# A change to a kernel

A Trainium2 kernel in raw Bass. Each change is traced through the code before it is run; then its result is given, and at the end why.

## The inputs

From the reference program:

~~~python
D_MODEL = 1024
BATCH = 1
SEQ = 256
DEPTH = 2
HEAD_DIM = 64
ROPE_THETA = 10000.0
NORM_EPS = 1e-6
GMLP_GROUPS = 4
GMLP_WIDTH = GMLP_GROUPS * HEAD_DIM
GMLP_CHUNK = 128
DIL_CONFIGS = ((128, 1), (512, 4), (2048, 16))
DIL_HEADS_PER_GROUP = 4
DIL_HEADS = DIL_HEADS_PER_GROUP * len(DIL_CONFIGS)
DIL_WIDTH = DIL_HEADS * HEAD_DIM
DIL_OUT_WIDTH = DIL_HEADS_PER_GROUP * HEAD_DIM
EVEN_IN = 2 * GMLP_WIDTH + 3 * DIL_WIDTH
EVEN_OUT = GMLP_WIDTH + DIL_OUT_WIDTH
MOBA_HEADS = 12
MOBA_WIDTH = MOBA_HEADS * HEAD_DIM
MOBA_BLOCK = 256
MOBA_TOPK = 3
MOBA_Q_CHUNK = 16
CONV_WIDTH = 256
CONV_TAPS = 3
ODD_IN = 3 * MOBA_WIDTH + 3 * CONV_WIDTH
ODD_OUT = MOBA_WIDTH + CONV_WIDTH
D_FF = 2816
N_EXPERTS = 8
TOP_K = 2
D_FF_EXPERT = 3584
N_EVEN = (DEPTH + 1) // 2
N_ODD = DEPTH // 2
kernel_name = "hybrid_gmlp_dilated_moba_shortconv_moe"
_drawn_inputs = setup_inputs
def setup_inputs(seed: int = 0) -> dict:
    key = jax.random.key(seed)
    ks = jax.random.split(key, 22)
    def nrm(k, shape, scale):
        return jax.random.normal(k, shape, jnp.float32) * scale
    def gain(k, shape):
        return 1.0 + 0.02 * jax.random.normal(k, shape, jnp.float32)
    ne, no = N_EVEN, N_ODD
    return {
        'x': nrm(ks[0], (BATCH, SEQ, D_MODEL), 1.0),
        'norm_mix': gain(ks[1], (DEPTH, D_MODEL)),
        'norm_ffn': gain(ks[2], (DEPTH, D_MODEL)),
        'w_in_ab': nrm(ks[3], (ne, D_MODEL, EVEN_IN), D_MODEL ** -0.5),
        'gmlp_v_gain': gain(ks[4], (ne, GMLP_WIDTH)),
        'gmlp_ws': nrm(ks[5], (ne, GMLP_GROUPS, GMLP_CHUNK, GMLP_CHUNK), GMLP_CHUNK ** -0.5),
        'gmlp_bs': 1.0 + 0.1 * jax.random.normal(ks[6], (ne, GMLP_GROUPS, GMLP_CHUNK), jnp.float32),
        'dil_q_gain': gain(ks[7], (ne, HEAD_DIM)),
        'dil_k_gain': gain(ks[8], (ne, HEAD_DIM)),
        'w_out_ab': nrm(ks[9], (ne, EVEN_OUT, D_MODEL), EVEN_OUT ** -0.5),
        'ffn_w_gate': nrm(ks[10], (ne, D_MODEL, D_FF), D_MODEL ** -0.5),
        'ffn_w_up': nrm(ks[11], (ne, D_MODEL, D_FF), D_MODEL ** -0.5),
        'ffn_w_down': nrm(ks[12], (ne, D_FF, D_MODEL), D_FF ** -0.5),
        'w_in_cd': nrm(ks[13], (no, D_MODEL, ODD_IN), D_MODEL ** -0.5),
        'moba_q_gain': gain(ks[14], (no, HEAD_DIM)),
        'moba_k_gain': gain(ks[15], (no, HEAD_DIM)),
        'conv_w': nrm(ks[16], (no, CONV_TAPS, CONV_WIDTH), CONV_TAPS ** -0.5),
        'w_out_cd': nrm(ks[17], (no, ODD_OUT, D_MODEL), ODD_OUT ** -0.5),
        'router_w': nrm(ks[18], (no, D_MODEL, N_EXPERTS), D_MODEL ** -0.5),
        'moe_w_gate': nrm(ks[19], (no, N_EXPERTS, D_MODEL, D_FF_EXPERT), D_MODEL ** -0.5),
        'moe_w_up': nrm(ks[20], (no, N_EXPERTS, D_MODEL, D_FF_EXPERT), D_MODEL ** -0.5),
        'moe_w_down': nrm(ks[21], (no, N_EXPERTS, D_FF_EXPERT, D_MODEL), D_FF_EXPERT ** -0.5),
    }
def setup_inputs(seed=0):
    import zlib
    import numpy as np
    out = dict(_drawn_inputs(seed))
    spreads = {}
    factors = {'gmlp_v_gain': 3.596,
     'dil_q_gain': 3.278,
     'dil_k_gain': 4.932,
     'moba_q_gain': 8.0,
     'moba_k_gain': 8.0}
    for name, (base, spread) in spreads.items():
        noise = np.random.default_rng([zlib.crc32(name.encode()), seed]).standard_normal(out[name].shape)
        drawn = base * np.exp(spread * noise) if base else spread * noise
        out[name] = __import__('jax').numpy.asarray(drawn.astype(out[name].dtype))
    for name, factor in factors.items():
        out[name] = (out[name] * factor).astype(out[name].dtype)
    return out
~~~

## The kernel

This version passes the check below. Parts that the changes do not touch are left out, as marked.

~~~python
from contextlib import ExitStack
import numpy as np
import concourse.bass as bass
from concourse import mybir
F32 = mybir.dt.float32
F32R = mybir.dt.float32r
BF16 = mybir.dt.bfloat16
I32 = mybir.dt.int32
ACT = mybir.ActivationFunctionType
ALU = mybir.AluOpType
AX = mybir.AxisListType
P = 128
SEQ, D = 256, 1024
TT = SEQ // P
KD = D // P
# ... lines 16 to 24 left out
NE = 8
# ... lines 26 to 30 left out
UNIT = 1024
SPLITS = 4
SLAB = 512
SLABS = FE // SLAB
JOB_TILES = 3 * SLABS
JOB_UNITS = JOB_TILES * TILE // UNIT
JOBS_MAX = NE + 3
JCOLS = JOBS_MAX + 1
# ... lines 39 to 45 stand in the diff
R_ROWS = R_CONV + 6
B_DQ, B_DK, B_MQ, B_MK, B_GV = 0, 64, 128, 192, 256
def constant_tables():
    c = np.zeros((P, C_COLS), np.float32)
    p = np.arange(P)
    c[:, C_ID:C_ID + P] = np.eye(P)
    c[:, C_IOTA:C_IOTA + P] = np.arange(P)[None, :]
    c[:, C_UP:C_UP + P] = p[:, None] < p[None, :]
    c[:, C_ONE:C_ONE + P] = 1.0
    inv = (1.0 / (np.float32(10000.0) ** (np.arange(0, HD, 2, dtype=np.float32) / HD))).astype(np.float32)
    ang = np.arange(SEQ, dtype=np.float32)[:, None] * inv[None, :]
    cos, sin = np.cos(ang).astype(np.float32), np.sin(ang).astype(np.float32)
    for t in range(TT):
        rows = slice(t * P, t * P + P)
        c[:, C_COS + t * HD:C_COS + (t + 1) * HD] = np.concatenate([cos[rows], cos[rows]], 1)
# ... lines 61 to 66 stand in the diff
        q = (t * P + p)[:, None]
        k = np.arange(keys)[None, :]
        for g, (window, dil) in enumerate(((128, 1), (512, 4), (2048, 16))):
            seen = (k <= q) & ((q - k) % dil == 0) & ((q - k) // dil <= window // dil)
            m[:, base + g * keys:base + (g + 1) * keys] = np.where(seen, 0.0, NEG)
    m[:, M_CAUSAL + P:M_CAUSAL + 2 * P] = np.where(p[None, :] <= p[:, None], 0.0, NEG)
    return c, m
def weight_stream(w_in_ab, w_out_ab, ffn_g, ffn_u, ffn_d, w_in_cd, w_out_cd):
# ... lines 75 to 89 left out
    units += by_rows(tile(w_out_ab, 0, 4, 0, D))
    first["ffn"] = len(units)
    widths = [min(SLAB, FF - c) for c in range(0, FF, SLAB)]
    for s in range(len(widths) + 1):
# ... lines 94 to 98 left out
        if s >= 1:
            units += by_rows(tile(ffn_d, (s - 1) * SLAB, widths[s - 1] // P, 0, D))
# ... lines 101 to 107 left out
    last = by_rows(tile(w_out_cd, 4 * P, 4, 0, D))
    units += last[2:] + last[:2] + by_rows(tile(w_out_cd, 0, 4, 0, D))
    first["moe"] = len(units)
    return tiles, units, first, widths
def decoder_trunk(nc, x, norm_mix, norm_ffn, w_in_ab, gmlp_v_gain, gmlp_ws, gmlp_bs, dil_q_gain, dil_k_gain,
# ... lines 113 to 121 left out
    with ExitStack() as ctx:
        base = (nc.sbuf_base + 31) // 32 * 32
        place = [base]
        def at(name, shape, dt, offset):
            return nc.alloc_sbuf_tensor_at(name, [P, *shape], dt, offset=offset)
        def keep(name, shape, dt=F32):
            size = int(np.prod(shape)) * (2 if dt == BF16 else 4)
            t = at(name, shape, dt, place[0])
            place[0] += (size + 31) // 32 * 32
            return t
        raw = keep("raw_ring", [RING, TILE])
        wh = keep("w_hi", [SPLITS, UNIT], F32R)
        wl = keep("w_lo", [SPLITS, UNIT], F32R)
        xres = keep("x_residual", [TT, D])
        cst = keep("const", [C_COLS])
        colpar = keep("col_params", [48])
        router = keep("router", [KD, NE])
# ... lines 139 to 145 stand in the diff
        ws_t = keep("gmlp_wT", [GG, P])
        R0 = place[0]
        act_hi = at("act_hi", [KD, SEQ], F32R, R0)
        act_lo = at("act_lo", [KD, SEQ], F32R, R0 + 8192)
        R1 = R0 + 16384
        end = R1 + 25600
        assert end <= nc.sbuf_usable_end, (end, nc.sbuf_usable_end)
        par_rows = at("par_rows", [P], F32, R1 + 8192)
        row_src = at("row_src", [512], F32, R1 + 8192 + 512)
        ws_in = at("gmlp_ws_in", [GG, P], F32, R1 + 8192 + 512 + 2048)
        xs = at("x_scaled", [TT, D], F32, R1)
        pqk = at("p_qk", [TT, 2 * QW], F32, R1)
        pv = at("p_v", [TT, QW], F32, R1 + 12288)
        uv = at("p_uv", [TT, 2 * GW], F32, R1 + 18432)
        tmp = at("rope_tmp", [2, QW // 2], F32, R1 + 22528)
        qT = at("qT", [6, SEQ], F32, R0)
        kT = at("kT", [6, SEQ], F32, R0 + 6144)
        cat_ab = at("cat_ab", [TT, 512], F32, R0 + 12288)
        cat_c = [at("cat_c0", [QW], F32, R1 + 22528), at("cat_c1", [QW], F32, R1 + 19456)]
        probs = at("probs", [2, 768], F32, R1)
        probs_t = at("probs_T", [2, 768], F32, R1 + 6144)
        conv_z = at("conv_z", [2, SEQ], F32, R1 + 18432)
        conv_y = at("conv_y", [2, SEQ], F32, R0 + 12288)
        conv_b = at("conv_b", [2, SEQ], F32, R0 - 2048)
        fh_hi = at("ffn_h_hi", [2, 4, SEQ], F32R, R1)
        fh_lo = at("ffn_h_lo", [2, 4, SEQ], F32R, R1 + 8192)
        fsg = at("ffn_silu", [2, SEQ], F32, R1 + 16384)
        fh = at("ffn_h", [2, SEQ], F32, R1 + 18432)
        xg_hi = at("xg_hi", [KD, P], F32R, R0)
        xg_lo = at("xg_lo", [KD, P], F32R, R0 + 4096)
        msg = at("moe_silu", [2, SLAB], F32, R0 + 8192)
        mh = at("moe_h", [2, SLAB], F32, R0 + 12288)
# ... lines 178 to 190 stand in the diff
            return ctx.enter_context(nc.semaphore(name))
        slot_loaded = [sem(f"slot_loaded{i}") for i in range(RING)]
        first_part_loaded = sem("first_part_loaded")
        x_loaded, const_loaded, par_loaded = sem("x_loaded"), sem("const_loaded"), sem("par_loaded")
        rows_loaded, ws_loaded, router_loaded = sem("rows_loaded"), sem("ws_loaded"), sem("router_loaded")
        hi_ready, lo_ready, unit_used = sem("hi_ready"), sem("lo_ready"), sem("unit_used")
        dve_chain, act_chain, pool_chain = sem("dve_chain"), sem("act_chain"), sem("pool_chain")
        setup_pe, ws_masked, wsT_ready = sem("setup_pe"), sem("ws_masked"), sem("wsT_ready")
        col_ready, row_ready, rope_ready = sem("col_ready"), sem("row_ready"), sem("rope_ready")
        sq_act, ms_ready, std_ready, rstd_ready = sem("sq_act"), sem("ms_ready"), sem("std_ready"), sem("rstd_ready")
        xs_act, xs_dve = sem("xs_act"), sem("xs_dve")
        xt_done, xt_hi, xt_lo = sem("xt_done"), sem("xt_hi"), sem("xt_lo")
        proj_act = sem("proj_act")
        sq_ready, sq_used = sem("squares_ready"), sem("squares_used")
        head_ms, head_std, head_rstd = sem("head_ms"), sem("head_std"), sem("head_rstd")
# ... lines 206 to 212 stand in the diff
        pT_done, pT_ready, o_done, o_ready = sem("probsT_done"), sem("probsT_ready"), sem("o_done"), sem("o_ready")
        ct_done, ct_hi, ct_lo = sem("catT_done"), sem("catT_hi"), sem("catT_lo")
        sum_done, res_added = sem("sum_done"), sem("residual_added")
        fsg_ready, fh_ready, fh_hi_ready, fh_lo_ready = (
            sem("ffn_silu_ready"), sem("ffn_h_ready"), sem("ffn_h_hi"), sem("ffn_h_lo"))
        cv_copied, cv_z, cv_ready = sem("conv_copied"), sem("conv_z_ready"), sem("conv_ready")
        lg_done, diff_ready, exp_ready, sel_ready = sem("logits_done"), sem("diff_ready"), sem("exp_ready"), sem("sel_ready")
        count_ready = sem("count_tables_ready")
        cnt_done, meta_ready = sem("counts_done"), sem("meta_ready")
        pick_ready, gather_done, xg_hi_ready, xg_lo_ready = (
            sem("pick_ready"), sem("gather_done"), sem("xg_hi_ready"), sem("xg_lo_ready"))
        silu_ready, h_ready = sem("silu_ready"), sem("h_ready")
        hT_done, hT_hi, hT_lo = sem("hT_done"), sem("hT_hi"), sem("hT_lo")
        y_zeroed, y_act, y_dve = sem("y_zeroed"), sem("y_act"), sem("y_dve")
        last_done, last_added = sem("last_done"), sem("last_added")
        comb_done, comb_added = sem("combine_done"), sem("combine_added")
        pickT_done, pickT_ready, zeroed = sem("pickT_done"), sem("pickT_ready"), sem("zeroed")
        out_stored = sem("out_stored")
# ... lines 231 to 249 left out
        def split_hi(act, u):
# ... lines 251 to 259 left out
            act.activation(part(wh, u, w), raw_unit(u), ACT.Copy).then_inc(hi_ready, 1)
        def split_lo(dve, u):
# ... lines 262 to 265 left out
            dve.tensor_tensor(part(wl, u, w), raw_unit(u), part(wh, u, w).bitcast(F32),
                              ALU.subtract).then_inc(lo_ready, 1)
        def moe_raw(i, q):
            return raw[:, i % RING, q * UNIT:(q + 1) * UNIT]
        def moe_split_hi(act, j, v):
# ... lines 271 to 275 left out
            act.activation(wh[:, v % SPLITS, :], moe_raw(i, q), ACT.Copy).then_inc(hi_ready, 1)
        def moe_split_lo(dve, j, v):
            i, q = divmod(v, TILE // UNIT)
            dve.wait_ge(hi_ready, j * JOB_UNITS + (U_MOE + v + 1))
            dve.tensor_tensor(wl[:, v % SPLITS, :], moe_raw(i, q), wh[:, v % SPLITS, :].bitcast(F32),
                              ALU.subtract).then_inc(lo_ready, 1)
# ... lines 282 to 287 left out
        def rope_part(eng, link, scratch, which, part_, roped):
# ... lines 289 to 302 left out
            link(eng.tensor_tensor(t1, t1, t2, ALU.add))
# ... lines 304 to 328 left out
        def _(sp):
            sp.dma_start(xres[:, :, :], x[0].rearrange("(t p) d -> p t d", p=P)).then_inc(x_loaded, 16)
            sp.dma_start(cst[:, :], const_f32).then_inc(const_loaded, 16)
# ... lines 332 to 352 left out
            def job_loads(e, j, static_first):
                for i, (kind, s) in enumerate(job_steps):
# ... lines 355 to 358 left out
                    if kind == "d":
                        src = moe_w_down[0, e, s * SLAB:(s + 1) * SLAB, :]
                        dst = raw[:, i % RING, :].rearrange("p (k f) -> p k f", k=4)
                    else:
                        w = moe_w_gate if kind == "g" else moe_w_up
# ... lines 364 to 371 left out
            with sp.Fori(1, NE - 1) as j:
                job_loads(bass.ds(j, 1), j, False)
            sp.wait_ge(meta_ready, 1)
            jobs = sp.value_load(meta[0:1, 0:1], min_val=NE, max_val=JOBS_MAX)
            with sp.Fori(NE - 1, jobs) as j:
                e = sp.value_load(meta[0:1, bass.ds(j - (NE - 2), 1)], min_val=0, max_val=NE - 1)
                job_loads(bass.ds(e, 1), j, False)
            sp.wait_ge(lo_ready, jobs * JOB_UNITS + (U_MOE - JOB_UNITS + (2 * RING + 1) * (TILE // UNIT)))
# ... lines 380 to 387 left out
        def _(pool):
# ... lines 389 to 391 left out
            pool.dma_start(msk[:, :], const_mask).then_inc(masks_loaded, 16)
# ... lines 393 to 402 left out
            def rope_tables(gq, gk):
                for n, g in enumerate((gq, gk)):
                    gain = rowpar[:, g:g + HD]
                    for half in range(2):
                        lo = half * HH
                        hi = HH - lo
                        last = pool.tensor_tensor(
                            rope_t[:, 2 * n + 1, :, lo:lo + HH],
                            cst[:, C_SIN:C_SIN + TT * HD].rearrange("p (t d) -> p t d", t=TT)[:, :, lo:lo + HH],
                            gain[:, hi:hi + HH].unsqueeze(1).broadcast_to([P, TT, HH]), ALU.mult)
                    last = pool.tensor_tensor(
                        rope_t[:, 2 * n, :, :],
                        cst[:, C_COS:C_COS + TT * HD].rearrange("p (t d) -> p t d", t=TT),
# ... lines 416 to 435 left out
            conv_s = rowpar[:, B_GV:B_GV + SEQ]
# ... lines 437 to 439 left out
            for back in (1, 2):
                for c in range(2):
                    step(pool.tensor_scalar(conv_s[:, 0:SEQ - back], conv_z[:, c, 0:SEQ - back],
                                            taps[2 - back][:, c:c + 1], None, ALU.mult))
                    step(pool.tensor_tensor(conv_y[:, c, back:SEQ], conv_y[:, c, back:SEQ],
                                            conv_s[:, 0:SEQ - back], ALU.add))
            pool.tensor_tensor(conv_y[:, :, :], conv_y[:, :, :], conv_b[:, :, :], ALU.mult).then_inc(cv_ready, 1)
            pool.wait_ge(ct_lo, 6)
            pool.memset(rt[:, T_GSLOT:T_GSLOT + 1], 0.0)
            pool.memset(rt[:, T_JP:T_JP + TT * JCOLS], -1.0)
            pool.memset(rt[:, T_JG:T_JG + TT * JCOLS], 0.0).then_inc(zeroed, 1)
            pool.tensor_copy(count_t[:, :, :],
# ... lines 452 to 463 stand in the diff
                pe.matmul(out_, sh, mh_, start=start, stop=False)
                pe.matmul(out_, sh, ml_, start=False, stop=False)
                return pe.matmul(out_, sl, mh_, start=False, stop=stop)
            def setup():
                pe.wait_ge(const_loaded, 16)
                pe.wait_ge(par_loaded, 64)
                pe.transpose(ps[:, 0, 0:R_ROWS], par_rows[0:R_ROWS, :], cst[0:R_ROWS, 0:R_ROWS]).then_inc(setup_pe, 1)
            def setup_rows():
                pe.wait_ge(rows_loaded, 80)
                pe.matmul(bank(4), cst[0:1, C_ONE:C_ONE + P], row_src[0:1, :], start=True, stop=True).then_inc(setup_pe, 1)
            def setup_ws():
                pe.wait_ge(ws_masked, 1)
                for g in range(GG):
                    mm = pe.transpose(ps[:, 5, g * P:(g + 1) * P], ws_in[:, g, :], ident)
                mm.then_inc(setup_pe, 1)
            def norm_T(n):
                for q in range(4):
                    pe.wait_ge(xs_act, 2 * n + q // 2 + 1)
                    pe.wait_ge(xs_dve, 2 * n + q // 2 + 1)
                    for kk in range(2):
                        for t in range(TT):
                            k = 2 * q + kk
                            mm = pe.transpose(ps[:, 4 + q, (kk * TT + t) * P:(kk * TT + t + 1) * P],
                                              xs[:, t, k * P:(k + 1) * P], ident)
                    mm.then_inc(xt_done, 1)
# ... lines 489 to 513 left out
            def heads_T(layer):
# ... lines 515 to 518 left out
                for i, (which, b0) in enumerate(heads_order):
# ... lines 520 to 525 left out
                    for bb in range(2):
                        for t in range(TT):
                            blk = 2 * b0 + bb
                            c0 = which * QW + blk * P
                            mm = pe.transpose(ps[:, bank_, (bb * TT + t) * P:(bb * TT + t + 1) * P],
                                              pqk[:, t, c0:c0 + P], ident)
# ... lines 532 to 543 left out
            def attention(layer):
# ... lines 545 to 555 left out
                def turn(n):
# ... lines 557 to 559 left out
                    for b in range(3 * (items[n][0] + 1)):
                        mm = pe.transpose(ps[:, 4 + b // 4, (b % 4) * P:(b % 4 + 1) * P],
                                          probs[:, n % 2, b * P:(b + 1) * P], ident)
# ... lines 563 to 602 left out
            def cat_T(layer):
# ... lines 604 to 607 left out
                for r in range(2 + layer):
                    for bb in range(2):
                        for t in range(TT):
                            blk = 2 * r + bb
                            src = cat_ab[:, t, blk * P:(blk + 1) * P] if layer == 0 else cat_c[t][:, blk * P:(blk + 1) * P]
                            mm = pe.transpose(ps[:, 4 * layer + r, (bb * TT + t) * P:(bb * TT + t + 1) * P], src, ident)
# ... lines 614 to 629 left out
            def ffn():
                u = first["ffn"]
                for s in range(len(widths) + 1):
                    if s < len(widths):
                        for bb in range(widths[s] // P):
# ... lines 635 to 637 left out
                            for which in range(2):
                                pe.wait_ge(lo_ready, u + 1)
                                o = ps[:, b % 4, which * SEQ:(which + 1) * SEQ]
# ... lines 641 to 663 left out
            def conv_projection():
                for z in range(3):
                    for c in range(2):
                        u = first["conv"] + 2 * z + c
                        pe.wait_ge(lo_ready, u + 1)
                        o = ps[:, 4 + z, c * SEQ:(c + 1) * SEQ]
# ... lines 670 to 705 left out
            pe.wait_ge(sel_ready, 1)
            pe.wait_ge(count_ready, 1)
            sel = [sel_b[:, t, :] for t in range(TT)]
            up, ones = count_t[:, 0, :], count_t[:, 1, :]
            pe.matmul(ps[:, 1, 0:8], up, sel[0], start=True, stop=True)
            pe.matmul(ps[:, 1, 8:16], ones, sel[0], start=True, stop=False)
            pe.matmul(ps[:, 1, 8:16], up, sel[1], start=False, stop=True)
# ... lines 713 to 727 stand in the diff
                for n, b in enumerate((5, 4, 3, 1)):
                    t, half = divmod(n, 2)
                    cs = slice(half * 512, half * 512 + 512)
                    pe.matmul(bank(b), pick_t[:, t, :], y_hi[:, cs], start=True, stop=False)
                    mm = pe.matmul(bank(b), pick_t[:, t, :], y_lo[:, cs], start=False, stop=True)
                mm.then_inc(comb_done, 1)
            def transpose_h(j, i):
                pe.wait_ge(h_ready, SLABS * j + (i + 1))
                if i >= 1:
                    pe.wait_ge(hT_lo, SLABS * j + i)
                for c in range(4):
                    mm = pe.transpose(ps[:, 4, c * P:(c + 1) * P], mh[:, i % 2, c * P:(c + 1) * P], ident)
                mm.then_inc(hT_done, 1)
            pe.wait_ge(zeroed, 2)
# ... lines 742 to 747 stand in the diff
            with pe.Fori(0, jobs) as j:
                for v, (kind, i) in enumerate(job_steps):
                    if kind == "g" and i == 1:
                        pe.wait_ge(comb_added, j + 1)
                    if kind == "g" and i >= 2:
                        pe.wait_ge(silu_ready, SLABS * j + (i - 1))
                    if kind == "u" and i >= 2:
                        pe.wait_ge(h_ready, SLABS * j + (i - 1))
                    if kind == "d" and i == 0:
                        pe.wait_ge(y_dve, 2 * j + 2)
                    if kind == "d":
                        pe.wait_ge(hT_lo, SLABS * j + (i + 1))
                    for q in range(4):
# ... lines 761 to 764 left out
                        if kind == "d":
# ... lines 766 to 769 left out
                        else:
                            b = (0 if kind == "g" else 2) + i % 2
# ... lines 772 to 777 left out
                    if kind == "g" and i == 0:
                        combine(j)
                    if kind == "g" and i >= 1:
                        transpose_h(j, i - 1)
                    if kind == "g" and i == 2:
                        for t in range(TT):
                            pe.transpose(ps[:, 5, t * P:(t + 1) * P], pick[:, t, :].bitcast(F32), ident)
                        for t in range(TT):
# ... lines 786 to 791 stand in the diff
            pe.wait_ge(xg_lo_ready, 2 * jobs + 2)
            for half in range(2):
                pe.wait_ge(y_dve, 2 * jobs + (half + 1))
                cs = slice(half * 512, half * 512 + 512)
                for t in range(TT):
                    o = bank(QUARTER_BANKS[half * TT + t])
                    pe.matmul(o, pick_t[:, t, :], y_hi[:, cs], start=True, stop=False)
                    pe.matmul(o, pick_t[:, t, :], y_lo[:, cs], start=False, stop=True).then_inc(last_done, 1)
        @block.scalar
        def _(act):
            def norm(n):
# ... lines 803 to 807 left out
                act.activation(xs[:, 0, :], xres[:, 0, :], ACT.Square, accum_out=small[:, SS:SS + 1]).then_inc(sq_act, 1)
# ... lines 809 to 811 left out
                for half in range(2):
                    cs = slice(half * 512, half * 512 + 512)
                    act.activation(xs[:, 0, cs], xres[:, 0, cs], ACT.Copy, scale=small[:, RS:RS + 1]).then_inc(xs_act, 1)
# ... lines 815 to 818 left out
                for q in range(4):
                    act.wait_ge(xt_done, 4 * n + q + 1)
                    for kk in range(2):
                        k = 2 * q + kk
                        g = gain_rows[n] + k
                        ins = act.activation(act_hi[:, k, :], ps[:, 4 + q, kk * SEQ:(kk + 1) * SEQ], ACT.Copy,
# ... lines 825 to 828 left out
            def project(u0, u1, layer):
                u, c = u0, 0
                while u < u1:
# ... lines 832 to 842 left out
                    else:
                        dst = pqk[:, :, m * 512:m * 512 + ncol] if m < 3 else pv[:, :, (m - 3) * 512:(m - 3) * 512 + ncol]
                        act.activation(dst, ps[:, b:b + TT, 0:ncol], ACT.Copy).then_inc(proj_act, 1)
                    if c == 1 and layer == 0:
                        act.wait_ge(setup_pe, 3)
                        act.activation(ws_t[:, :, :], ps[:, 5, :].rearrange("p (g f) -> p g f", g=GG),
                                       ACT.Copy).then_inc(wsT_ready, 1)
# ... lines 850 to 870 left out
            def heads_T(layer):
                for i in (0, 2, 4):
                    which, b0 = heads_order[i]
                    act.wait_ge(qkT_done, 6 * layer + i + 1)
                    act.activation((qT, kT)[which][:, 2 * b0:2 * b0 + 2, :],
                                   ps[:, heads_banks[layer][i], :].rearrange("p (b f) -> p b f", b=2), ACT.Copy).then_inc(qkT_act, 1)
            def attention(layer):
                o0 = 8 * layer
                for n in range(9):
# ... lines 880 to 890 left out
                    if n >= 1:
# ... lines 892 to 896 left out
                        act.activation(probs_t[:, m % 2, 0:nb * P],
                                       ps[:, 4:6, :].rearrange("p b f -> p (b f)")[:, 0:nb * P],
                                       ACT.Copy).then_inc(pT_ready, 1)
                    if n == 7 and layer == 1:
                        act.wait_ge(cv_ready, 1)
                        act.wait_ge(s_done, 16)
                        act.activation(act_hi[:, 6:8, :], conv_y[:, :, :], ACT.Copy).then_inc(ct_hi, 1)
            def cat_T(layer):
                for r in range(2 + layer):
                    act.wait_ge(ct_done, 2 * layer + r + 1)
                    act.activation(act_hi[:, 2 * r:2 * r + 2, :],
                                   ps[:, 4 * layer + r, :].rearrange("p (b f) -> p b f", b=2), ACT.Copy).then_inc(ct_hi, 1)
            def ffn():
                u = first["ffn"]
                for s in range(len(widths) + 1):
                    if s < len(widths):
                        for bb in range(widths[s] // P):
# ... lines 914 to 920 left out
                            act.activation(fsg[:, b % 2, :], ps[:, b % 4, 0:SEQ], ACT.Silu).then_inc(fsg_ready, 1)
                            act.wait_ge(fh_ready, b + 1)
                            act.activation(fh_hi[:, s % 2, bb, :], fh[:, b % 2, :], ACT.Copy).then_inc(fh_hi_ready, 1)
# ... lines 924 to 938 left out
            act.activation(router_hl[:, :, 0, :], router[:, :, :], ACT.Copy).then_inc(router_hi_ready, 1)
# ... lines 940 to 944 left out
            for z in range(3):
                for c in range(2):
                    split_hi(act, first["conv"] + 2 * z + c + SPLITS)
                act.wait_ge(unit_used, first["conv"] + 2 * z + 2)
                if z != 1:
                    act.activation(conv_z[:, :, :] if z == 0 else conv_b[:, :, :],
                                   ps[:, 4 + z, :].rearrange("p (c f) -> p c f", c=2), ACT.Copy).then_inc(cv_copied, 1)
            heads_T(1)
            attention(1)
            cat_T(1)
# ... lines 955 to 963 stand in the diff
            act.preload_act_table(ACT.Silu)
            def gathered(j1):
                for k in range(KD):
                    if k % 4 == 0:
                        act.wait_ge(gather_done, 2 * j1 + (k // 4 + 1))
                    g = gain_rows[3] + k
                    ins = act.activation(xg_hi[:, k, :], ps[:, 1 if k < 4 else 3, (k % 4) * P:(k % 4 + 1) * P], ACT.Copy,
# ... lines 971 to 973 left out
            def turned_h(j, i):
                act.wait_ge(hT_done, SLABS * j + (i + 1))
                act.activation(mh_hi[:, :, :], ps[:, 4, :].rearrange("p (c f) -> p c f", c=4), ACT.Copy).then_inc(hT_hi, 1)
            def y_out(j):
                act.wait_ge(unit_used, j * JOB_UNITS + U_MOE)
                for half in range(2):
                    act.activation(y_hi[:, half * 512:(half + 1) * 512], bank(6 + half), ACT.Copy,
# ... lines 981 to 985 left out
            act.wait_ge(meta_ready, 1)
            jobs = act.value_load(meta[0:1, 0:1], min_val=NE, max_val=JOBS_MAX)
            with act.Fori(0, jobs) as j:
                y_out(j)
                moe_split_hi(act, j, SPLITS - 1)
                for v, (kind, i) in enumerate(job_steps):
                    for w in range(4 * v + SPLITS, min(4 * v + 4 + SPLITS, JOB_UNITS + SPLITS - 1)):
                        moe_split_hi(act, j, w)
                    if kind == "g":
# ... lines 995 to 1000 left out
                        if i == 2:
                            act.wait_ge(pickT_done, j + 1)
                            act.activation(pick_t[:, :, :], ps[:, 5, 0:TT * P].rearrange("p (t f) -> p t f", t=TT), ACT.Copy)
                            act.activation(rt[:, T_GSLOT:T_GSLOT + 1], ps[:, 5, TT * P:TT * P + 1],
                                           ACT.Copy).then_inc(pickT_ready, 1)
                    if kind == "d" and i == SLABS - 2:
                        turned_h(j, SLABS - 1)
                        gathered(j + 1)
            y_out(jobs)
        @block.vector
        def _(dve):
# ... lines 1012 to 1016 left out
            def norm(n):
# ... lines 1018 to 1021 left out
                link(dve.tensor_tensor_reduce(xs[:, 1, :], xres[:, 1, :], xres[:, 1, :], 1.0, 0.0, ALU.mult, ALU.add,
                                              small[:, SS + 1:SS + 2]))
                dve.wait_ge(sq_act, n + 1)
                dve.tensor_scalar(small[:, MS:MS + 2], small[:, SS:SS + 2], 1.0 / D, EPS, ALU.mult,
                                  ALU.add).then_inc(ms_ready, 1)
# ... lines 1027 to 1029 left out
                for half in range(2):
                    cs = slice(half * 512, half * 512 + 512)
                    dve.tensor_scalar(xs[:, 1, cs], xres[:, 1, cs], small[:, RS + 1:RS + 2], None,
                                      ALU.mult).then_inc(xs_dve, 1)
# ... lines 1034 to 1039 left out
                for q in range(4):
                    dve.wait_ge(xt_hi, 4 * n + q + 1)
                    for kk in range(2):
                        k = 2 * q + kk
                        g = gain_rows[n] + k
                        ins = dve.scalar_tensor_tensor(
                            out=act_lo[:, k, :], in0=ps[:, 4 + q, kk * SEQ:(kk + 1) * SEQ], scalar=colpar[:, g:g + 1],
                            in1=act_hi[:, k, :].bitcast(F32), op0=ALU.mult, op1=ALU.subtract)
# ... lines 1048 to 1050 left out
            def group_sums(src, heads, dst):
                sq = tmp[:, 0, 0:heads * HD]
                link(dve.tensor_tensor(sq, src, src, ALU.mult))
                link(dve.tensor_reduce(dst, sq.rearrange("p (h d) -> p h d", d=HD), AX.X, ALU.add))
# ... lines 1055 to 1059 left out
            def project(u0, u1, layer):
                u, c = u0, 0
                while u < u1:
# ... lines 1063 to 1078 left out
                    if m == "g":
                        for t_ in range(TT):
                            group_sums(uv[:, t_, GW:2 * GW], GG, small[:, HSS + t_ * GG:HSS + (t_ + 1) * GG])
                        dve.tensor_scalar(small[:, HMS:HMS + 8], small[:, HSS:HSS + 8], 1.0 / HD, EPS,
                                          ALU.mult, ALU.add).then_inc(gv_ms, 1)
                    if m in (1, 2):
                        for r in range(2):
# ... lines 1086 to 1088 left out
                            dve.tensor_reduce(sums[:, :, 6 * r:6 * r + 6], tmp[:, :, :].rearrange("p t (h d) -> p t h d", d=HD),
                                              AX.X, ALU.add).then_inc(sq_used, 1)
                    if m == 2:
                        dve.wait_ge(sq_used, 4 * layer + 4)
                        dve.tensor_scalar(small[:, HMS + 8:HMS + HN], small[:, HSS + 8:HSS + HN], 1.0 / HD, EPS,
                                          ALU.mult, ALU.add).then_inc(head_ms, 1)
# ... lines 1095 to 1109 left out
            def attention(layer):
                o0 = 8 * layer
                dve.wait_ge(masks_loaded, 16)
                for n in range(10):
                    if n < 8:
# ... lines 1115 to 1119 left out
                        if layer == 0:
                            m0 = (M_DIL0, M_DIL1)[tt]
                            link(dve.tensor_tensor_reduce(
                                probs[:, n % 2, 0:3 * keys].rearrange("p (s k) -> p s k", s=3), scores_psum(n),
                                msk[:, m0:m0 + 3 * keys].rearrange("p (s k) -> p s k", s=3), 1.0, NEG, ALU.add, ALU.max,
# ... lines 1125 to 1127 left out
                        else:
                            m0 = M_CAUSAL + P - tt * P
                            for seg in range(3):
                                ins = dve.tensor_tensor_reduce(
                                    probs[:, n % 2, seg * keys:(seg + 1) * keys], scores_psum(n)[:, seg, :],
                                    msk[:, m0:m0 + keys], 1.0, NEG, ALU.add, ALU.max,
# ... lines 1134 to 1139 left out
                    if n == 1 and layer == 0:
                        dve.wait_ge(gy_done, 1)
                        y = ps[:, 6, :].rearrange("p (t g d) -> p t g d", t=TT, g=GG)
                        for g in range(GG):
                            ins = dve.scalar_tensor_tensor(
                                out=cat_ab[:, :, g * HD:(g + 1) * HD], in0=y[:, :, g, :],
                                scalar=colpar[:, R_BS + g:R_BS + g + 1], in1=uv[:, :, g * HD:(g + 1) * HD],
                                op0=ALU.add, op1=ALU.mult)
                        ins.then_inc(gcat_ready, 1)
                    if n == 8 and layer == 1:
                        dve.wait_ge(ct_hi, 3)
                        dve.tensor_tensor(act_lo[:, 6:8, :], conv_y[:, :, :], act_hi[:, 6:8, :].bitcast(F32),
                                          ALU.subtract).then_inc(ct_lo, 1)
# ... lines 1153 to 1173 left out
            def cat_T(layer):
                for r in range(2 + layer):
                    dve.wait_ge(ct_hi, 3 * layer + r + 1)
                    dve.tensor_tensor(act_lo[:, 2 * r:2 * r + 2, :], ps[:, 4 * layer + r, :].rearrange("p (b f) -> p b f", b=2),
                                      act_hi[:, 2 * r:2 * r + 2, :].bitcast(F32), ALU.subtract).then_inc(ct_lo, 1)
            def residual(n, u_end):
                for t in range(TT):
# ... lines 1181 to 1184 left out
                    for half in range(2):
                        v = xres[:, t, half * 512:(half + 1) * 512]
                        ins = dve.tensor_tensor(v, v, bank((0 if n == 2 else 4) + 2 * t + half), ALU.add)
                    ins.then_inc(res_added, 1)
            def ffn():
                u = first["ffn"]
                for s in range(len(widths) + 1):
                    if s < len(widths):
                        for bb in range(widths[s] // P):
# ... lines 1194 to 1198 left out
                            dve.tensor_tensor(fh[:, b % 2, :], fsg[:, b % 2, :], ps[:, b % 4, SEQ:2 * SEQ],
                                              ALU.mult).then_inc(fh_ready, 1)
                            dve.wait_ge(fh_hi_ready, b + 1)
                            dve.tensor_tensor(fh_lo[:, s % 2, bb, :], fh[:, b % 2, :], fh_hi[:, s % 2, bb, :].bitcast(F32),
                                              ALU.subtract).then_inc(fh_lo_ready, 1)
# ... lines 1204 to 1220 left out
            dve.tensor_tensor(router_hl[:, :, 1, :], router[:, :, :], router_hl[:, :, 0, :].bitcast(F32),
                              ALU.subtract).then_inc(router_lo_ready, 1)
# ... lines 1223 to 1248 left out
            dve.wait_ge(zeroed, 1)
# ... lines 1250 to 1253 left out
            link(dve.tensor_tensor(lgv, lgv, lg2[:, :, 1, :], ALU.add))
# ... lines 1255 to 1258 left out
            dve.tensor_tensor(r(T_DIFF, TT).unsqueeze(2), mx[:, :, 1:2], mx[:, :, 0:1], ALU.subtract).then_inc(diff_ready, 1)
            other = lgv.unsqueeze(2).broadcast_to([P, TT, NE, NE])
            own = lgv.unsqueeze(3).broadcast_to([P, TT, NE, NE])
            lower = cst[:, C_LT:C_LT + 64].rearrange("p (e f) -> p e f", e=NE).unsqueeze(1).broadcast_to([P, TT, NE, NE])
# ... lines 1263 to 1266 left out
            link(dve.tensor_tensor(c1, c1, c2, ALU.add))
            link(dve.tensor_reduce(r2(T_RANK).rearrange("p (t e) -> p t e", t=TT), c1, AX.X, ALU.add))
# ... lines 1269 to 1272 left out
            link(dve.tensor_scalar(r(T_POS, TT * NE), ps[:, 1, 0:TT * NE], 1.0, None, ALU.add))
            dve.tensor_scalar(r(T_OVER, NE), ps[:, 1, TT * NE:TT * NE + NE], P + 0.5, None, ALU.is_gt)
            link(dve.tensor_tensor(r2(T_POS), r2(T_POS), r2(T_SEL), ALU.mult))
            for t in range(TT):
                ins = dve.tensor_scalar(r(T_JP + t * JCOLS, NE), r(T_POS + t * NE, NE), -1.0, None, ALU.add)
            link(ins)
            def job_gates(jn):
                for t in range(TT):
                    jg = rt[:, bass.ds(jn + (T_JG + t * JCOLS), 1)]
                    ins = dve.tensor_copy(rt[:, T_GTOK + t:T_GTOK + t + 1], jg)
                return ins
            def choose(jn):
                for t in range(TT):
# ... lines 1286 to 1291 stand in the diff
                        dve.wait_ge(xg_hi_ready, 2 * j1 + (k // 4 + 1))
                    g = gain_rows[3] + k
                    ins = dve.scalar_tensor_tensor(
                        out=xg_lo[:, k, :], in0=ps[:, 1 if k < 4 else 3, (k % 4) * P:(k % 4 + 1) * P],
                        scalar=colpar[:, g:g + 1], in1=xg_hi[:, k, :].bitcast(F32), op0=ALU.mult, op1=ALU.subtract)
                    if k % 4 == 3:
                        ins.then_inc(xg_lo_ready, 1)
            def turned_h(j, i):
                dve.wait_ge(hT_hi, SLABS * j + (i + 1))
                dve.tensor_tensor(mh_lo[:, :, :], ps[:, 4, :].rearrange("p (c f) -> p c f", c=4),
                                  mh_hi[:, :, :].bitcast(F32), ALU.subtract).then_inc(hT_lo, 1)
            def y_out(j):
                for half in range(2):
                    cs = slice(half * 512, half * 512 + 512)
                    dve.wait_ge(y_act, 2 * j + (half + 1))
                    ins = dve.scalar_tensor_tensor(out=y_lo[:, cs], in0=bank(6 + half), scalar=rt[:, T_GSLOT:T_GSLOT + 1],
                                                   in1=y_hi[:, cs].bitcast(F32), op0=ALU.mult, op1=ALU.subtract)
                    ins.then_inc(y_dve, 1)
            def add_out(j):
                dve.wait_ge(comb_done, j + 1)
                dve.wait_ge(lo_ready, j * JOB_UNITS + U_MOE)
                for n, b in enumerate((5, 4, 3, 1)):
                    t, half = divmod(n, 2)
                    v = xres[:, t, half * 512:(half + 1) * 512]
# ... lines 1316 to 1321 stand in the diff
            link(dve.reciprocal(r(T_G1, TT), r(T_DEN, TT)))
            link(dve.tensor_tensor(r(T_G2, TT), r(T_G1, TT), r(T_EXP, TT), ALU.mult))
            link(dve.tensor_tensor(r2(T_Q), r2(T_SEL), r2(T_TMP), ALU.subtract))
            for t in range(TT):
                ins = dve.tensor_scalar(r(T_Q + t * NE, NE), r(T_Q + t * NE, NE), r(T_G2 + t), None, ALU.mult)
            link(ins)
            for t in range(TT):
                ins = dve.scalar_tensor_tensor(out=r(T_GATE + t * NE, NE), in0=r(T_TMP + t * NE, NE), scalar=r(T_G1 + t),
                                               in1=r(T_Q + t * NE, NE), op0=ALU.mult, op1=ALU.add)
# ... lines 1331 to 1336 left out
            link(dve.tensor_tensor(c1, r(T_OVER, NE).unsqueeze(1).broadcast_to([P, NE, NE]),
                                   cst[:, C_LT:C_LT + 64].rearrange("p (e f) -> p e f", e=NE), ALU.mult))
            link(dve.tensor_reduce(r(T_OIDX, NE), c1, AX.X, ALU.add))
            link(dve.scalar_tensor_tensor(out=r2(T_Q), in0=r2(T_SEL), scalar=-float(P), in1=r2(T_POS), op0=ALU.mult, op1=ALU.add))
            for k in range(JOBS_MAX - NE):
                ins = dve.scalar_tensor_tensor(out=r(T_W + k * NE, NE), in0=r(T_OIDX, NE), scalar=float(k), in1=r(T_OVER, NE),
# ... lines 1343 to 1345 left out
            def dot(a, b, start, dst):
                at_ = T_CMP2 + products[0] * NE
                products[0] += 1
                return dve.tensor_tensor_reduce(r(at_, NE), a, b, 1.0, start, ALU.mult, ALU.add, dst)
            for k in range(JOBS_MAX - NE):
# ... lines 1351 to 1355 left out
                ins = dot(cst[:, C_IOTA:C_IOTA + NE], w, 0.0, r(T_F + 2 + k))
            link(ins)
            link(dve.tensor_reduce(r(T_F), r(T_OVER, NE), AX.X, ALU.add))
            link(dve.tensor_scalar(r(T_F), r(T_F), float(NE), None, ALU.add))
            link(dve.memset(r(T_F + 1), float(NE - 1)))
            dve.tensor_copy(meta[:, 0:5], r(T_F, 5)).then_inc(meta_ready, 1)
# ... lines 1362 to 1366 left out
            dve.wait_ge(meta_ready, 1)
            jobs = dve.value_load(meta[0:1, 0:1], min_val=NE, max_val=JOBS_MAX)
            with dve.Fori(0, jobs) as j:
                y_out(j)
                moe_split_lo(dve, j, SPLITS - 1)
                for v, (kind, i) in enumerate(job_steps):
                    for w in range(4 * v + SPLITS, min(4 * v + 4 + SPLITS, JOB_UNITS + SPLITS - 1)):
                        moe_split_lo(dve, j, w)
                    if kind == "g" and i == 0:
                        add_out(j)
                    if kind == "g" and i >= 1:
# ... lines 1378 to 1386 stand in the diff
                        if i >= 2:
                            dve.wait_ge(hT_done, SLABS * j + (i - 1))
                        dve.tensor_tensor(mh[:, i % 2, :], msg[:, i % 2, :], bank(2 + i % 2), ALU.mult).then_inc(h_ready, 1)
                    if kind == "d" and i == SLABS - 2:
                        turned_h(j, SLABS - 1)
                        gathered(j + 1)
            y_out(jobs)
            for n in range(2 * TT):
# ... lines 1395 to 1397 left out
                dve.tensor_tensor(v, v, bank(QUARTER_BANKS[n]), ALU.add).then_inc(last_added, 1)
# ... lines 1399 to 1401 left out
def kernel(**inputs):
# ... lines 1403 to 1406 left out
    for name in _INS:
        a = np.ascontiguousarray(inputs[name])
        arrays[f"in_{name}"] = a
        args.append(nc.dram_tensor(f"in_{name}", a.shape, mybir.dt.from_np(a.dtype), kind="ExternalInput").ap())
    for name, a in zip(("const_f32", "const_mask"), constant_tables()):
        arrays[name] = a
        args.append(nc.dram_tensor(name, a.shape, mybir.dt.from_np(a.dtype), kind="ExternalInput").ap())
    args.append(nc.dram_tensor("out", (1, SEQ, D), F32, kind="ExternalOutput").ap())
# ... lines 1415 to 1417 left out
~~~

## The check

Each version is built for the chip and then run in the instruction-level simulator with its race detector on. The run must end, and the outputs must be finite and agree with the reference within bounds. A version can fail by a data race, a semaphore race, a deadlock, NaN or inf, wrong values, a read of memory that it has not written, or a refusal by the build. The simulator fills memory that was never written with NaN and refuses most reads of bytes that still belong to an earlier tile. The race detector takes semaphore waits and drains, with what follows from them, as order. Queue order serves between TensorE's matmuls and transposes, except in the row-tile case below; on another engine it does not order a compute instruction's write after an earlier compute instruction's read, whatever the distance. It also counts as data races, when nothing orders them, two engines on one PSUM bank and 32-partition quadrant, reads included; two matmuls from different row tiles of one tiling mode into one bank and quadrant; and two Pool instructions in which different Q7 cores both read or both write the same 16 partitions, the cores being counted from each operand's start partition. A wait on an engine's compute instruction covers its earlier compute instructions. Most reads of SBUF or PSUM bytes last written under another tensor's name are refused, padding included.

## Change 1, to the kernel above

~~~diff
--- before.py
+++ after.py
@@ -39,7 +39,9 @@
 OUT_CD_ORDER = (6, 7, 4, 5, 0, 1, 2, 3)
 C_ID, C_IOTA, C_UP, C_ONE = 0, 128, 256, 384
 C_COS, C_SIN, C_LT = 512, 640, 768
-C_COLS = C_LT + 64
+C_TOK = C_LT + 64
+C_COLS = C_TOK + 2
+EMPTY = 1024
 M_DIL0, M_DIL1, M_CAUSAL = 0, 384, 1152
 M_COLS = M_CAUSAL + 256
 R_MIX, R_FFN, R_BS, R_CONV = 0, 16, 32, 36
@@ -61,6 +63,8 @@
         c[:, C_SIN + t * HD:C_SIN + (t + 1) * HD] = np.concatenate([-sin[rows], sin[rows]], 1)
     e = np.arange(NE)
     c[:, C_LT:C_LT + 64] = (e[None, :] < e[:, None]).reshape(1, 64)
+    for t in range(TT):
+        c[:, C_TOK + t] = p + t * P - EMPTY
     m = np.zeros((P, M_COLS), np.float32)
     for t, base in ((0, M_DIL0), (1, M_DIL1)):
         keys = P * (t + 1)
@@ -139,7 +143,7 @@
         router_hl = keep("router_hi_lo", [KD, 2, NE], F32R)
         small = keep("small", [352])
         meta = keep("meta", [8], I32)
-        xs_lo = at("x_scaled_lo", [TT, D], F32R, place[0])
+        slot_row = keep("slot_row", [1], I32)
         msk = keep("masks", [M_COLS], BF16)
         rope_t = keep("rope_tables", [4, TT, HD])
         rowpar = keep("row_params", [512])
@@ -178,13 +182,14 @@
         mh_hi = at("moe_hT_hi", [4, P], F32R, R1)
         mh_lo = at("moe_hT_lo", [4, P], F32R, R1 + 2048)
         y_hi = at("moe_y_hi", [D], F32R, R1 + 4096)
-        xs_hi = at("x_scaled_hi", [TT, D], F32R, R1 + 8192)
+        xg_rows = at("xg_rows", [D], F32, R1 + 8192)
         y_lo = at("moe_y_lo", [D], F32R, R1 + 16384)
         pick = at("pick", [TT, P], F32R, R1 + 20480)
         pick_t = at("pick_T", [TT, P], F32R, R1 + 21504)
         rt = at("routing", [520], F32, R1 + 22528)
         count_t = at("count_tables", [2, P], BF16, R1 + 24608)
         sel_b = at("selected", [TT, NE], BF16, R1 + 25120)
+        x_rows = nc.dram_tensor("x_rows", (SEQ, D), F32, kind="Internal").ap()
         ps = ctx.enter_context(nc.psum_tensor("psum", [P, 8, 512], F32))
         ident = cst[:, C_ID:C_ID + P]
         def sem(name):
@@ -206,7 +211,8 @@
         q_roped, k_roped = sem("q_roped"), sem("k_roped")
         gv_ms, gv_std, gv_rstd, gv_ready = sem("gv_ms"), sem("gv_std"), sem("gv_rstd"), sem("gv_ready")
         router_hi_ready, router_lo_ready = sem("router_hi_ready"), sem("router_lo_ready")
-        xs_hi_ready, xs_lo_ready, masks_loaded = sem("xs_hi_ready"), sem("xs_lo_ready"), sem("masks_loaded")
+        masks_loaded, x_rows_stored, x_rows_gathered = sem("masks_loaded"), sem("x_rows_stored"), sem("x_rows_gathered")
+        slot_row_done, slot_row_ready = sem("slot_row_done"), sem("slot_row_ready")
         qkT_done, qkT_act, qkT_dve = sem("qkT_done"), sem("qkT_act"), sem("qkT_dve")
         gy_done, gcat_ready = sem("gy_done"), sem("gcat_ready")
         s_done, max_ready, p_ready = sem("scores_done"), sem("max_ready"), sem("probs_ready")
@@ -452,12 +458,27 @@
                              cst[:, C_UP:C_UP + 2 * P].rearrange("p (n f) -> p n f", n=2)).then_inc(count_ready, 1)
             pool.memset(pick_t[:, :, :].bitcast(F32), 0.0)
             pool.memset(y_lo[:, :].bitcast(F32), 0.0)
-            pool.wait_ge(xs_hi_ready, 1)
+            pool.memset(xg_rows[:, :], 0.0)
             pool.wait_ge(xs_act, 8)
             pool.wait_ge(xs_dve, 8)
-            pool.tensor_tensor(xs_lo[:, :, :], xs[:, :, :], xs_hi[:, :, :].bitcast(F32), ALU.subtract).then_inc(xs_lo_ready, 1)
-            pool.wait_ge(xs_lo_ready, 1)
+            pool.dma_start(x_rows.rearrange("(t p) d -> p t d", p=P), xs[:, :, :]).then_inc(x_rows_stored, 16)
+            pool.wait_ge(x_rows_stored, 16)
             pool.memset(y_hi[:, :].bitcast(F32), 0.0).then_inc(zeroed, 1)
+            def gather_rows(j1, first_job):
+                pool.wait_ge(slot_row_ready, j1 + 1)
+                if first_job:
+                    pool.wait_ge(zeroed, 2)
+                else:
+                    pool.wait_ge(gather_done, 2 * j1)
+                pool.indirect_dma_start(
+                    out=xg_rows[:, :], out_offset=None, in_=x_rows[:, :],
+                    in_offset=bass.IndirectOffsetOnAxis(ap=slot_row[:, 0:1], axis=0),
+                    bounds_check=SEQ - 1, oob_is_err=False).then_inc(x_rows_gathered, 16)
+            gather_rows(0, True)
+            pool.wait_ge(meta_ready, 1)
+            jobs = pool.value_load(meta[0:1, 0:1], min_val=NE, max_val=JOBS_MAX)
+            with pool.Fori(0, jobs) as j:
+                gather_rows(j + 1, False)
         @block.tensor
         def _(pe):
             def three(out_, sh, sl, mh_, ml_, start, stop):
@@ -713,15 +734,18 @@
             pe.matmul(ps[:, 1, 16:24], ones, sel[0], start=True, stop=False)
             pe.matmul(ps[:, 1, 16:24], ones, sel[1], start=False, stop=True).then_inc(cnt_done, 1)
             def gather(j1):
-                pe.wait_ge(xs_lo_ready, 1)
-                pe.wait_ge(pick_ready, j1 + 1)
+                pe.wait_ge(x_rows_gathered, 16 * j1 + 16)
                 for k in range(KD):
-                    o = ps[:, 1 if k < 4 else 3, (k % 4) * P:(k % 4 + 1) * P]
-                    for t in range(TT):
-                        pe.matmul(o, xs_hi[:, t, k * P:(k + 1) * P], pick[:, t, :], start=t == 0, stop=False)
-                        mm = pe.matmul(o, xs_lo[:, t, k * P:(k + 1) * P], pick[:, t, :], start=False, stop=t == TT - 1)
+                    mm = pe.transpose(ps[:, 1 if k < 4 else 3, (k % 4) * P:(k % 4 + 1) * P],
+                                      xg_rows[:, k * P:(k + 1) * P], ident)
                     if k % 4 == 3:
                         mm.then_inc(gather_done, 1)
+            def slot_rows(j1):
+                pe.wait_ge(pick_ready, j1 + 1)
+                for t in range(TT):
+                    mm = pe.matmul(ps[:, 5, 0:1], pick[:, t, :].bitcast(F32), cst[:, C_TOK + t:C_TOK + t + 1],
+                                   start=t == 0, stop=t == TT - 1)
+                mm.then_inc(slot_row_done, 1)
             def combine(j):
                 pe.wait_ge(y_dve, 2 * j + 2)
                 pe.wait_ge(xg_lo_ready, 2 * j + 2)
@@ -742,6 +766,7 @@
             for half in range(2):
                 mm = pe.matmul(bank(6 + half), pick_t[:, 0, :], y_hi[:, 0:512], start=True, stop=True)
             mm.then_inc(y_zeroed, 1)
+            slot_rows(0)
             gather(0)
             pe.wait_ge(meta_ready, 1)
             jobs = pe.value_load(meta[0:1, 0:1], min_val=NE, max_val=JOBS_MAX)
@@ -786,6 +811,9 @@
                             mm = pe.matmul(ps[:, 5, TT * P:TT * P + 1], pick[:, t, :].bitcast(F32),
                                            rt[:, T_GTOK + t:T_GTOK + t + 1], start=t == 0, stop=t == TT - 1)
                         mm.then_inc(pickT_done, 1)
+                    if kind == "g" and i == 3:
+                        pe.wait_ge(pickT_ready, j + 1)
+                        slot_rows(j + 1)
                     if kind == "d" and i == SLABS - 2:
                         transpose_h(j, SLABS - 1)
                         gather(j + 1)
@@ -955,9 +983,6 @@
             for u in range(first["out_cd"], first["moe"]):
                 split_hi(act, u + SPLITS)
             norm(3)
-            act.wait_ge(xs_act, 8)
-            act.wait_ge(xs_dve, 8)
-            act.activation(xs_hi[:, :, :], xs[:, :, :], ACT.Copy).then_inc(xs_hi_ready, 1)
             act.preload_act_table(ACT.Exp)
             act.wait_ge(diff_ready, 1)
             act.activation(rt[:, T_EXP:T_EXP + 2], rt[:, T_DIFF:T_DIFF + 2], ACT.Exp).then_inc(exp_ready, 1)
@@ -1286,6 +1311,9 @@
                     jp = rt[:, bass.ds(jn + (T_JP + t * JCOLS), 1)]
                     ins = dve.tensor_scalar(pick[:, t, :], cst[:, C_IOTA:C_IOTA + P], jp, None, ALU.is_equal)
                 ins.then_inc(pick_ready, 1)
+            def slot_rows(j1):
+                dve.wait_ge(slot_row_done, j1 + 1)
+                dve.tensor_scalar(slot_row[:, 0:1], ps[:, 5, 0:1], float(EMPTY), None, ALU.add).then_inc(slot_row_ready, 1)
             def gathered(j1, halves=(0, 1)):
                 for k in range(KD // 2 * halves[0], KD // 2 * (halves[-1] + 1)):
                     if k % 4 == 0:
@@ -1316,6 +1344,7 @@
                     ins = dve.tensor_tensor(v, v, bank(b), ALU.add)
                 ins.then_inc(comb_added, 1)
             choose(0)
+            slot_rows(0)
             moe_split_lo(dve, 0, 0)
             dve.wait_ge(exp_ready, 1)
             link(dve.tensor_scalar(r(T_DEN, TT), r(T_EXP, TT), 1.0, None, ALU.add))
@@ -1378,9 +1407,10 @@
                         turned_h(j, i - 1)
                     if kind == "g" and i == 2:
                         dve.wait_ge(pickT_done, j + 1)
-                        dve.wait_ge(gather_done, 2 * j + 2)
                         job_gates(j + 1)
                         choose(j + 1)
+                    if kind == "g" and i == 4:
+                        slot_rows(j + 1)
                     if kind == "u":
                         dve.wait_ge(silu_ready, SLABS * j + (i + 1))
                         dve.wait_ge(unit_used, j * JOB_UNITS + (U_MOE + 4 * v + 4))
~~~

### Trace

1. Hunks in order.
- Constants: C_TOK adds 2 columns holding p + t*128 - 1024; EMPTY = 1024.
- Memory: xs_lo (an overlay) goes and slot_row [1] I32 is kept. xs_hi (R1+8192..16384) goes and xg_rows [1024] F32 takes R1+8192..12288. x_rows is an internal DRAM tensor [256, 1024].
- Semaphores: xs_hi_ready and xs_lo_ready go; x_rows_stored, x_rows_gathered, slot_row_done and slot_row_ready come.
- Pool: the wait on xs_hi_ready, the xs_lo subtract and the wait on xs_lo_ready go. A memset of xg_rows, a DMA of xs to x_rows, and an indirect gather per job come.
- PE: gather becomes eight transposes of xg_rows into banks 1 and 3. slot_rows writes bank 5, column 0, before the loop and at g step 3.
- ACT: two waits and the xs_hi copy go.
- DVE: slot_rows reads bank 5 and writes slot_row. The gather_done wait before choose goes.

2. Values. For a filled slot the matmul of pick with C_TOK gives token - 1024, and DVE adds 1024, giving the token 0..255. An empty slot gives 0 + 1024 = 1024, above `bounds_check=SEQ - 1`, with `oob_is_err=False`. That row keeps its old contents, zero from the memset or an earlier job's row. Its pick column is zero, so its result does not reach a token. The values are finite and small.

3. Gather source. The DMA reads xs after `pool.wait_ge(xs_act, 8)` and `pool.wait_ge(xs_dve, 8)`. Each norm raises both by 2, so 8 means norm 3 is fully scaled. x_rows is read by the gather only after `x_rows_stored` 16, the full completion count. The gain is still applied after the gather, through colpar.

4. Is the memset of xg_rows ordered after older users of R1+8192..12288? Those are pqk, probs_T (R1+6144..12288) and fh_lo. `pool.wait_ge(ct_lo, 6)` counts 2 for layer 0, 1 for the conv part and 3 for cat_T(1). The cat_T(1) chain passes through the attention outputs, so PE reads of probs_T are finished. The wait closes this.

5. slot_row over trips. Trip j = 0: DVE writes slot_row for j1 = 1 at g step 4. Job 0's gather had read it, and DVE saw the end of that through x_rows_gathered 16, PE transposes, ACT xg_hi and `dve.wait_ge(xg_hi_ready, ...)`. A middle trip j = 4 repeats this with gathered(4) at the end of trip 3. The last trip prepares j1 = jobs in the same way.

6. xg_rows over trips. `gather_rows(j + 1, False)` waits gather_done 2*(j+1); at j = 0 that is 2, both halves of gather(0) read. PE's gather(j1) waits 16*j1+16. Only one gather is in flight at a time, because the next needs gather_done, which comes after PE's wait on the previous count. No completion count is shared ambiguously.

7. pick over trips. DVE choose(j+1) no longer waits gather_done. The readers are slot_rows(j), whose slot_row_done DVE has already waited for, and the transposes and matmuls at g step 2, which pickT_done closes. The removal is sound.

8. Bank 5. At g step 3 PE waits pickT_ready j+1, so ACT has finished reading. DVE reads at g step 4. PE's next write to bank 5 is combine(j+1), after `pe.wait_ge(y_dve, 2 * j + 2)` of the next trip, which DVE raises after its slot_rows read. The earlier add_out read of this trip is covered by comb_added at g step 1.

9. Deadlock at the start? Pool stores x_rows, then raises zeroed to 2; PE passes `pe.wait_ge(zeroed, 2)`, runs slot_rows(0) on pick_ready 1 from choose(0); DVE raises slot_row_ready 1; Pool gathers; PE goes on. No cycle appears.

10. Removed waits on Pool. `pool.wait_ge(xs_hi_ready, 1)` is gone. What did it carry? On ACT the copy followed `norm(3)`, which contains `act.wait_ge(xt_done, 4 * n + q + 1)`, up to 16 for n = 3. xt_done is raised by PE's norm_T after its transposes of `xs[:, t, k * P:(k + 1) * P]`. The old wait therefore told Pool that PE had finished reading xs.

11. What does Pool overwrite? y_hi is at R1+4096, [1024] F32R, thus R1+4096..8192. xs is at R1, [2, 1024] F32, thus R1..8192. y_hi lies exactly on xs[:, 1, :]. PE reads those bytes in norm_T(3), for every k with t = 1.

12. Does a remaining wait order `pool.memset(y_hi[:, :].bitcast(F32), 0.0)` after those transposes? Pool now waits ct_lo 6 (before norm 3), xs_act 8, xs_dve 8 and x_rows_stored 16. The xs_act and xs_dve waits cover the writes of xs. PE's q = 2 and q = 3 transposes wait for the same value 8, so they start beside Pool's DMA, not before it. x_rows_stored reports only Pool's own DMA. The printed Pool lines between ct_lo and the memset hold no other wait. The stretch with the PE call norm_T(3) is left out, but ACT needs xt_done up to 16 from it.

13. Could the DMA's roughly 2 µs hide this? The Trainium skill's overview says unsynchronised engines need semaphores between them, and the check counts only waits and drains as order. Elapsed time closes nothing. The Pool write and PE read of R1+4096..8192 are unordered.

14. Space grows by about 64 bytes; the total cannot be formed, RING being left out. The indirect DMA is issued from Pool, where indirect DMAs belong. The fp32 transposes into PSUM and the int32 slot_row written to SBUF raise no objection.

15. Weighing. Values, loop counts and bank 5 hold. The removed wait on xs_hi_ready leaves the y_hi memset unordered with PE's norm 3 transposes of xs[:, 1, :], on every schedule and before the first job. A data race is the expected first failure.

Verdict before the run: it fails with a data race (chance of passing: 6 in 100).

### Result

The version failed with a data race.

~~~text
RaceCondition: Single-core race (core 0)
WRITE(moe_y_hi_94) without proper synchronization with prior op READ(x_scaled_69) which is PE instruction #2460, but this WRITE is only synchronized with PE instructions through #2458.
Prior Instruction I-3555 :  PE Matmult out=[dt.float32@psum_set+2176:[[4096, 128], [1, 128]]] in=[dt.float32@const_53_set:[[834, 128], [1, 128]], dt.float32@x_scaled_69_set+1024:[[2048, 128], [1, 128]]] start_tensor_calc=True stop_tensor_calc=True is_transpose=True tile_size=(128, 128) tile_position=(0, 0) 
[cut]
~~~

## Trying a fix

Steps 10 to 12 found it: PE #2460 reads x_scaled_69 at +1024, so `xs[:, 1, 0:128]`, into psum +2176, bank 4, column 128: the q = 0 transpose. The moe_y_hi_94 memset needs a wait for PE, `xt_done` 16, covering q = 3 too. The message is cut afterwards.

~~~diff
--- before.py
+++ after.py
@@ -464,4 +464,5 @@
             pool.dma_start(x_rows.rearrange("(t p) d -> p t d", p=P), xs[:, :, :]).then_inc(x_rows_stored, 16)
             pool.wait_ge(x_rows_stored, 16)
+            pool.wait_ge(xt_done, 16)
             pool.memset(y_hi[:, :].bitcast(F32), 0.0).then_inc(zeroed, 1)
             def gather_rows(j1, first_job):
~~~

Four norms raise `xt_done` by 4 each, so 16 follows the last transpose of xs, and the y_hi memset comes after it. PE reaches that count before `pe.wait_ge(zeroed, 2)`, so no cycle forms. No space is added. The remaining risk is a second fault hidden so far: the indirect gather, the skipped rows, or bank 5 in the job loop. Those chains close when recounted from the printed lines. Chance of passing: 84 in 100.

The patched version passed the check.

The run confirms that the wait on `xt_done` 16 removes the race and that no later fault was hidden behind it; the patched version was not run on a chip. The patch cures the fault. It gives up only an overlap of the `y_hi` memset with norm 3's transposes, which the kernel before the change did not have either. That PE reaches 16 before its wait on `zeroed` 2 rests on left-out lines.

## Why change 1 failed

The check takes waits and drains as order, and the remaining waits, which show `xs` written and Pool's own DMA finished, are not ordered after PE's norm 3 reads of `xs`. The Trainium skill's overview also calls unsynchronised access to the same memory a real hazard. Before the change `pool.wait_ge(xs_hi_ready, 1)` protected the memset, likely through `norm(3)`'s `xt_done` waits.

On a chip a late transpose could read zeros. The DMA wait makes that less likely but does not exclude it (not run).

The trace in hindsight. The verdict before the run was right, by the real cause. Steps 10 to 12 decided it, and their finding holds. Recounted: `xt_done` reaches 4*3 + 3 + 1 = 16, `ct_lo` 2 + 1 + 3 = 6, and space grows by 32 + 32 bytes. Step 4's list of older users is incomplete: `par_rows`, `row_src` and `ws_in` also overlap R1+8192..12288. They are setup buffers and no result points at them. Step 12 names the q = 2 and q = 3 transposes; the message reports one of q = 0, which waits for 7. Its "not before it" says too much: nothing orders those transposes with Pool's DMA, so they may start before it or after it. Step 10 places the `xt_done` waits inside `norm(3)`, where lines are left out; the patched version's pass with a wait on 16 agrees with it. That version keeps the rest of the change as it was, so its pass also agrees with steps 5 to 8 on `slot_row`, `xg_rows`, `pick` and bank 5.

To carry over. When a change deletes a copy and the wait on its semaphore, list which other engines' reads that wait also covered, and check every later write to overlaid bytes against them. A wait showing that a buffer was written covers its readers only if the signal it counts is itself ordered after their reads.
